# A change to a kernel

A Trainium2 kernel in raw Bass. Each change is traced through the code before it is run; then its result is given, and at the end why.

## The inputs

From the reference program:

~~~python
D_MODEL = 2048
BATCH = 1
SEQ = 256
DEPTH = 1
CHUNK = 64
EPS = 1e-6
S5_GROUPS = 32
S5_GROUP_DIM = 16
S5_WIDTH = S5_GROUPS * S5_GROUP_DIM
S5_STATE = 64
S5_DT_MIN = 1e-3
S5_DT_MAX = 1e-1
HG_HEADS = 6
HG_DK = 128
HG_DV = 128
HG_KEY_WIDTH = HG_HEADS * HG_DK
HG_WIDTH = HG_HEADS * HG_DV
ML_HEADS = 4
ML_DH = 192
ML_WIDTH = ML_HEADS * ML_DH
ML_CONV = 4
MIX_WIDTH = S5_WIDTH + HG_WIDTH + ML_WIDTH
N_BRANCH = 3
FFN_DIM = 5632
FFN_CONV = 3
IN_WIDTHS = (S5_WIDTH,
             HG_KEY_WIDTH, HG_KEY_WIDTH,
             HG_WIDTH, HG_WIDTH,
             ML_WIDTH, ML_WIDTH, ML_WIDTH,
             ML_HEADS, ML_HEADS,
             N_BRANCH * D_MODEL)
IN_TOTAL = 12040
_first_inputs = first_inputs
_narrow_inputs = first_inputs
MLA_HEADS = 8
Q_LORA = 512
KV_LORA = 512
QK_NOPE = 128
QK_ROPE = 64
V_DIM = 128
ROPE_THETA = 10000.0
Q_BLOCK = 128
DIL_HEADS = 8
DIL_DIM = 128
DIL_PATTERNS = ((128, 1), (512, 4), (2048, 16))
DIL_BLOCK = 64
N_BRANCH_2 = 2
def setup_inputs(seed=0):
    out = dict(first_inputs(seed))
    for name, value in second_inputs(seed + 1).items():
        if name != "x":
            out[name + "_2"] = value
    return out
def setup_inputs(seed=0):
    import zlib
    import numpy as np
    out = dict(_drawn_inputs(seed))
    spreads = {}
    factors = {'g_mix_2': 8.0,
     'b_gate_2': 8.0,
     'g_cq_2': 8.0,
     'w_uq_2': 8.0,
     'g_ckv_2': 8.0,
     'w_ukv_2': 6.286,
     'g_q_nope_2': 8.0,
     'g_q_rope_2': 8.0,
     'g_k_nope_2': 8.0,
     'g_k_rope_2': 8.0,
     'g_q_dil_2': 64.0,
     'g_k_dil_2': 64.0,
     'w_o_mla_2': 6.285,
     'g_ffn_2': 29.765}
    for name, (base, spread) in spreads.items():
        noise = np.random.default_rng([zlib.crc32(name.encode()), seed]).standard_normal(out[name].shape)
        drawn = base * np.exp(spread * noise) if base else spread * noise
        out[name] = __import__('jax').numpy.asarray(drawn.astype(out[name].dtype))
    for name, factor in factors.items():
        out[name] = (out[name] * factor).astype(out[name].dtype)
    return out
~~~

## The kernel

This version passes the check below. Parts that the changes do not touch are left out, as marked.

~~~python
from contextlib import ExitStack
import numpy as np
import concourse.bass as bass
from concourse import mybir
F32 = mybir.dt.float32
R32 = mybir.dt.float32r
I32 = mybir.dt.int32
ALU = mybir.AluOpType
ACT = mybir.ActivationFunctionType
AX = mybir.AxisListType
P = 128
T = 256
TB = T // P
D = 2048
KT = D // P
EPS = 1e-6
RING = 4
UNIT = KT * P
AHEAD = 2
# ... lines 20 to 25 left out
ML = 4
ML_DH = 192
ML_TILES = 6
# ... lines 29 to 36 stand in the diff
MASKED = -1e30
TWO_PI = 2 * np.pi
# ... lines 39 to 47 left out
VAT, _n = {}, 0
for _name, _w in VEC:
    VAT[_name] = _n
    _n += _w
VCOLS = _n
# ... lines 53 to 63 left out
        self.sem, self.base, self.i, self.per, self.k = sem, 0, None, 0, 0
    def add(self, n=1):
# ... lines 66 to 71 left out
        self.base, self.k, self.i, self.per = self.base + self.k, 0, i, per
    def leave(self, rounds):
        assert self.k == self.per, (self.k, self.per)
        self.base, self.k, self.i, self.per = self.base + self.per * rounds, 0, None, 0
class Units:
    def __init__(self, landed, rounded, lowered, consumed, drained):
        self.pos = 0
        self.landed, self.rounded, self.lowered, self.consumed, self.drained = (
            [Count(s) for s in sems] for sems in (landed, rounded, lowered, consumed, drained))
    def next(self, drained=True, split=False):
        s = self.pos % RING
        self.pos += 1
        self.landed[s].add(16)
        before, free = self.consumed[s].value(), self.drained[s].value()
        self.consumed[s].add()
        if split:
            self.rounded[s].add()
            self.lowered[s].add()
        if drained:
            self.drained[s].add()
        return s, self.landed[s].value(), before, self.consumed[s].value(), free
# ... lines 93 to 102 left out
    def skip(self, n, drained=True, split=False):
        for _ in range(n):
            self.next(drained, split)
# ... lines 106 to 115 left out
def build(nc, t, out):
    with ExitStack() as ctx:
        def sb(name, shape, dt=F32):
            return ctx.enter_context(nc.sbuf_tensor(name, shape, dt))
        def alias(name, base, shape, at=0):
            return nc.alloc_sbuf_tensor_at(name, shape, R32, offset=base + at * T * 4)
        ring = sb("ring", [P, RING, UNIT])
        ring_base = nc.sbuf_base - RING * UNIT * 4
        xT = sb("xT", [P, KT, T])
        hT = sb("hT", [P, KT, T])
        hT_base = nc.sbuf_base - KT * T * 4
        vec = sb("vec", [P, VCOLS])
# ... lines 128 to 130 left out
        ones = sb("ones", [P, P])
        acol = sb("acol", [P, TB, ML])
        lb = sb("lb", [P, 4, HG])
        s5c = sb("s5c", [P, 16, S5_STATES])
        s5p = sb("s5p", [P, S5_STEPS, 2, S5_STATES])
        small = sb("small", [P, 2, 8])
        xms = sb("xms", [P, T])
        xrs = sb("xrs", [P, T])
        xtmp = sb("xtmp", [P, T])
        ARENA = nc.sbuf_bytes_remaining // 4 // 16 * 16
        arena = sb("arena", [P, ARENA])
        arena_base = nc.sbuf_base - ARENA * 4
        def tiles(at, n):
            assert at + n * T <= ARENA, (at + n * T, ARENA)
            return arena[:, at:at + n * T].rearrange("p (k t) -> p k t", t=T)
        w_low = alias("w_low", ring_base, [P, RING, UNIT])
# ... lines 147 to 153 stand in the diff
        acts_low = alias("acts_low", arena_base, [P, FF_TILES, T], 0)
        acts_high = alias("acts_high", arena_base, [P, FF_TILES, T], 44)
# ... lines 156 to 174 left out
        GA = tiles(W + 32 * T, 4)
# ... lines 176 to 181 stand in the diff
        QN, QR, KN = tiles(66 * T, 8), tiles(74 * T, 4), tiles(78 * T, 8)
        VM = arena[:, 86 * T:94 * T].rearrange("p (b h c) -> p b h c", b=TB, c=P)
        LSQ, LMS, LRS = tiles(78 * T, 4), tiles(82 * T, 1), tiles(83 * T, 1)
        SQ, MS, RS = tiles(94 * T, 8), tiles(102 * T, 8), tiles(110 * T, 8)
# ... lines 186 to 192 left out
        bank = [ctx.enter_context(nc.psum_tensor(f"bank{i}", [P, 2, T], F32)) for i in range(8)]
        bank_row = [b[:].rearrange("p a t -> p (a t)") for b in bank]
        def sem(name):
            return ctx.enter_context(nc.semaphore(name))
# ... lines 197 to 199 left out
        consumed = [sem(f"unit_consumed{s}") for s in range(RING)]
        drained = [sem(f"bank_drained{s}") for s in range(RING)]
        x_landed = [sem(f"x_landed{g}") for g in range(4)]
# ... lines 203 to 205 left out
        factor_turned, mix_done, h_normed = sem("token_factor_turned"), sem("mix_function_done"), sem("h_normalised")
        hmask_landed, band_landed, x_stored = sem("hmask_landed"), sem("band_landed"), sem("x_stored")
        ones_set = sem("ones_set")
# ... lines 209 to 215 stand in the diff
                                                               sem("ml_rows_log"), sem("ml_rows_ready"),
# ... lines 217 to 228 left out
        s5_scaled, s5_tabled = sem("s5_input_scaled"), sem("s5_turns_made")
# ... lines 230 to 237 stand in the diff
        acts_rounded, acts_lowered = sem("acts_rounded"), sem("acts_lowered")
        last_acts_lowered = sem("last_acts_lowered")
        down_drained = [sem(f"down_drained{b}") for b in range(2)]
# ... lines 241 to 243 left out
        block = ctx.enter_context(nc.Block())
# ... lines 245 to 252 stand in the diff
            return pick[:, part, HEADS - 1 - h:2 * HEADS - 1 - h]
        def each_tile(sq, n):
            return [[(picked(k), sq[:, k])] for k in range(n)]
        blk32, ident, causal = cst[:, 0], cst[:, 1], cst[:, 2]
# ... lines 257 to 271 stand in the diff
                 groups=[[(blk32, SQ[:, 0]), (blk32, SQ[:, 1])]]),
            dict(src=QD, sq=SQ, rows=HEADS, groups=each_tile(SQ, HEADS), n=P),
            dict(src=KD, sq=SQ, rows=HEADS, groups=each_tile(SQ, HEADS), n=P),
            dict(src=QN, sq=SQ, rows=HEADS, groups=each_tile(SQ, HEADS), n=P),
# ... lines 276 to 282 stand in the diff
            units = Units(landed, rounded, lowered, consumed, drained)
            gains = VAT["mix_norm"] + KT
            def load_x(g):
                sp.dma_start(xT[:, 4 * g:4 * g + 4], t["xT"][:, 4 * g:4 * g + 4]).then_inc(x_landed[g], 16)
            def load(src, cols=UNIT):
                s, _, before, _, _ = units.next(False)
# ... lines 289 to 357 left out
        def _(pe):
# ... lines 359 to 363 left out
            def mm(o, lhsT, rhs, first=True, last=True):
                return nc.tensor.matmul(o, lhsT, rhs, start=first, stop=last)
# ... lines 366 to 375 left out
            def unit_split(body, bank_used=True):
                s, _, _, _, free = units.next(split=True)
                pe.wait_ge(lowered[s], units.lowered[s].value())
                if bank_used and (not isinstance(free, int) or free > 0):
                    pe.wait_ge(drained[s], free)
                body(s).then_inc(consumed[s], 1)
            def rounds(n, body):
                with pe.Fori(0, n) as i:
                    units.enter(i)
                    for j in range(RING):
                        unit(body)
                units.leave(n)
            def rounds_split(n, body):
                with pe.Fori(0, n) as i:
                    units.enter(i, split=1)
                    for j in range(RING):
                        unit_split(body)
                units.leave(n)
            def mm3(o, s, c, high, low, first, last):
                c = slice(c * P, (c + 1) * P)
# ... lines 396 to 407 stand in the diff
            def merged_out(high, low):
                n = merges[0]
                merges[0] += 1
                def waits(k):
                    pe.wait_ge(merged_lowered, KT * n + k + 1)
                unit_split(project_split(high, low, waits))
# ... lines 414 to 430 stand in the diff
                return last
            def tokens(odd, high, low):
# ... lines 433 to 435 left out
                for q, kept in enumerate(units.token_flags(odd)):
                    s, _, _, _, _ = units.next(kept, True)
                    pe.wait_ge(lowered[s], units.lowered[s].value())
                    for b in range(TB):
# ... lines 440 to 474 stand in the diff
                    parts = [x for parts in n["groups"] for x in parts]
                    for k, (one, sq) in enumerate(parts):
                        last = mm(bank[4][0:HEADS, 0], one, sq, k == 0, k == len(parts) - 1)
                    last.then_inc(norm_summed, 1)
# ... lines 479 to 491 left out
            def rows_back():
# ... lines 493 to 498 stand in the diff
                    units.enter(i, turns=2, drained=0, split=1)
                    for c in down_free:
                        c.enter(i, 1)
                    for b in range(2):
                        pe.wait_ge(down_drained[b], down_free[b].value())
                        down_free[b].add()
                        for q in range(4):
                            s, _, _, _, _ = units.next(False, split=True)
# ... lines 507 to 515 left out
                            last.then_inc(consumed[s], 1)
# ... lines 517 to 525 stand in the diff
                    pe.wait_ge(start_summed, 1)
                    for k in range(4):
# ... lines 528 to 544 stand in the diff
                    last = mm(bank[7][0:ML, g], w_if[:, k, g * ML:(g + 1) * ML], hT[:, k], k == 0, k == KT - 1)
# ... lines 546 to 667 left out
            last.then_inc(consumed[s], 1)
            unit(project)
            Y = [MT[:, U0 + k] for k in range(4)] + [HQ[:, k] for k in range(6)] + [MT[:, O0 + k] for k in range(6)]
            def branches(s):
                for o, lo, hi in ((bank[s][:, 0], 0, 4), (bank[s][:, 1], 4, 10), (bank[4 + s][:, 0], 10, 16)):
                    for k in range(lo, hi):
                        last = mm(o, ring[:, s, k * P:(k + 1) * P], Y[k], k == lo, k == hi - 1)
# ... lines 675 to 693 stand in the diff
            banks_back()
            sum_squares()
# ... lines 696 to 711 left out
            pe.wait_ge(norm_done, 7)
            for j in range(3):
                unit(latent(CQ))
            pe.wait_ge(norm_done, 8)
            for j in range(2):
                unit(latent(CKV))
# ... lines 718 to 723 stand in the diff
                if j in (0, 4):
# ... lines 725 to 765 left out
            def branches2(s):
# ... lines 767 to 769 left out
                        last = mm(bank[s][:, half], ring[:, s, c:c + P], y[:, k], k == 0, k == HEADS - 1)
# ... lines 771 to 782 stand in the diff
        def _(act):
            units = Units(landed, rounded, lowered, consumed, drained)
            chain = Count(act_chain)
            norm = [0]
            A = nc.scalar.activation
            def link(ins):
                ins.then_inc(act_chain, 1)
                chain.add()
                act.wait_ge(act_chain, chain.value())
            def drain(body):
                s, _, _, there, _ = units.next()
                act.wait_ge(consumed[s], there)
                body(s).then_inc(drained[s], 1)
            def rounds(n, body, split=0):
                with act.Fori(0, n) as i:
                    units.enter(i)
                    if split:
                        ahead.enter(i, drained=0, split=1)
                    for j in range(RING):
                        if split:
                            round_weights(UNIT)
                        drain(lambda s: body(s, i * RING + j))
                units.leave(n)
                if split:
                    ahead.leave(n)
            ahead = Units(landed, rounded, lowered, consumed, drained)
            def round_weights(cols):
                s, there, _, _, _ = ahead.next(False, split=True)
                act.wait_ge(landed[s], there)
                A(w_high[:, s, 0:cols], ring[:, s, 0:cols], ACT.Copy).then_inc(rounded[s], 1)
            def round_rounds(n, cols):
                with act.Fori(0, n) as i:
                    ahead.enter(i, drained=0, split=1)
# ... lines 816 to 827 stand in the diff
                    s, _, _, there, _ = units.next(kept, True)
                    if split:
                        round_weights(UNIT)
                act.wait_ge(consumed[s], there)
                for b in range(TB):
                    A(dst[:, b, 4 * g:4 * g + 4].rearrange("p h c -> p (h c)"), bank_row[banks[b]],
                      ACT.Copy, scale=1.0 if factor is None else factor[:, b, 0:1]).then_inc(drained[banks[b]], 1)
# ... lines 835 to 838 left out
            def merge(high, whole):
# ... lines 840 to 845 left out
                for j in range(RING):
                    if j >= RING - AHEAD:
# ... lines 848 to 884 stand in the diff
                act.wait_ge(norm_mean, norm[0])
                if "rows" in n:
                    m, r = xms[0:n["rows"]], xrs[0:n["rows"]]
                else:
                    m, r = ((n[k][:] if n[k] in (xms, xrs) else n[k]) for k in ("ms", "rs"))
                A(r, m, ACT.Sqrt).then_inc(norm_rooted, 1)
# ... lines 891 to 1063 left out
            def feed_forward(convolved):
# ... lines 1065 to 1071 left out
                act.wait_ge(consumed[(units.pos - 1) % RING], units.consumed[(units.pos - 1) % RING].value())
                A(acts_high[:, SPLIT_UP:last], ACTS[:, SPLIT_UP:last], ACT.Copy).then_inc(acts_rounded, 1)
# ... lines 1074 to 1104 stand in the diff
                    A(a, bank[s][:], ACT.Copy)
                    return A(b, bank[4 + s][:], ACT.Copy)
                return body
            def tokens(j):
                def body(s):
                    A(VM[:, 0, 4 * j:4 * j + 4].rearrange("p h c -> p (h c)"), bank_row[s], ACT.Copy)
                    return A(VM[:, 1, 4 * j:4 * j + 4].rearrange("p h c -> p (h c)"), bank_row[4 + s], ACT.Copy)
                return body
# ... lines 1113 to 1162 left out
        def _(dve):
# ... lines 1164 to 1167 left out
            M, ADD, SUB, MAX, MIN = ALU.mult, ALU.add, ALU.subtract, ALU.max, ALU.min
            def link(ins):
                ins.then_inc(dve_chain, 1)
                chain.add()
                dve.wait_ge(dve_chain, chain.value())
            def stt(o, a, s, b, op0=M, op1=M, **kw):
                return V.scalar_tensor_tensor(out=o, in0=a, scalar=s, in1=b, op0=op0, op1=op1, **kw)
            def tt(o, a, b, op=M):
                return V.tensor_tensor(o, a, b, op)
            ahead = Units(landed, rounded, lowered, consumed, drained)
            def lower_weights(cols):
                s, _, _, _, _ = ahead.next(False, split=True)
                dve.wait_ge(rounded[s], ahead.rounded[s].value())
                tt(w_low[:, s, 0:cols], ring[:, s, 0:cols], w_high[:, s, 0:cols].bitcast(F32), SUB)\
                    .then_inc(lowered[s], 1)
            def lower_rounds(n, cols):
                with dve.Fori(0, n) as i:
                    ahead.enter(i, drained=0, split=1)
# ... lines 1186 to 1217 stand in the diff
                one = n["ms"] is xms
                ms, rs = (n["ms"][:], n["rs"][:]) if one else (n["ms"], n["rs"])
# ... lines 1220 to 1224 left out
                last.then_inc(norm_mean, 1)
# ... lines 1226 to 1237 stand in the diff
                norm[0] += 1
                casts[0] += 1
                dve.wait_ge(norm_summed, norm[0])
                ms, rs, tmp = xms[0:n["rows"]], xrs[0:n["rows"]], xtmp[0:n["rows"]]
                V.tensor_scalar(ms, bank[4][0:n["rows"], 0], 1.0 / n["n"], EPS, M, ADD).then_inc(norm_mean, 1)
                dve.wait_ge(norm_rooted, norm[0])
# ... lines 1244 to 1247 left out
                tt(rs, rs, tmp).then_inc(norm_rows, 1)
# ... lines 1249 to 1264 stand in the diff
            def skip(n, kept=True):
                units.skip(n * RING, kept)
            V.memset(ones[:], 1.0).then_inc(ones_set, 1)
            for b in range(2):
                V.memset(small[:, b], 0.0).then_inc(down_drained[b], 1)
# ... lines 1270 to 1578 left out
            def gated(parts):
                def body(i):
                    for j in range(RING):
# ... lines 1582 to 1597 left out
                                    link(last)
# ... lines 1599 to 1607 stand in the diff
                dve.wait_ge(raw_squared, KT * raws[0] + n + 1)
                if n > 1:
                    dve.wait_ge(raw_summed, (KT - 1) * raws[0] + n - 1)
                tt(xms[:], squares[0][:] if n == 1 else xms[:], squares[n % 2][:], ADD).then_inc(raw_summed, 1)
            def residual_raw(gain):
                for n in range(KT):
                    s, _, _, there, free = units.next()
                    lower_weights(UNIT)
# ... lines 1616 to 1632 stand in the diff
                        for q in range(4):
                            s, _, _, there, _ = units.next(False)
                            if cols[4 * b + q]:
                                lower_weights(cols[4 * b + q])
                        dve.wait_ge(consumed[s], there)
# ... lines 1638 to 1647 left out
            def merge(parts):
                body = gated(parts)
                looped(3, (2 * len(parts) - 2) * RING, body)
# ... lines 1651 to 1656 stand in the diff
                def w(c):
                    return vec[:, bass.ds(n * 4 + (VAT["ffn_conv"] + c), 1)]
                x = xtmp[:]
                tt(x, bank[s][:, 0], xrs[:]).then_inc(drained[s], 1)
# ... lines 1661 to 1687 left out
            def feed_forward(made, links):
# ... lines 1689 to 1703 left out
                for part in (slice(SPLIT_UP, FF_TILES - 2), slice(FF_TILES - 2, FF_TILES)):
                    acts.add()
                    dve.wait_ge(acts_rounded, acts.value())
# ... lines 1707 to 1728 stand in the diff
            cos, sin = band[:, 4:5], band[:, 5:6]
            def rope(x1, x2, n):
                c, s = cos.broadcast_to([P, n, T]), sin.broadcast_to([P, n, T])
                a, b, c2 = MS[:, 0:n], MS[:, 2:2 + n], MS[:, 4:4 + n]
# ... lines 1733 to 1790 left out
            down(0)
# ... lines 1792 to 1806 stand in the diff
                    merged.add()
                    pool.wait_ge(merged_rounded, merged.value())
                    c = bass.ds(i, 1)
                    lower(low[:, c], whole[:, c], high[:, c]).then_inc(merged_lowered, 1)
# ... lines 1811 to 1820 left out
            def lower_weights():
                s, _, _, _, _ = ahead.next(False, split=True)
                pool.wait_ge(rounded[s], ahead.rounded[s].value())
                lower(w_low[:, s], ring[:, s], w_high[:, s]).then_inc(lowered[s], 1)
            ahead.skip(22, False, split=True)
            lower_merged(out_high, out_low, G)
# ... lines 1827 to 1833 stand in the diff
            lower_acts()
# ... lines 1835 to 1862 left out
    at = np.cumsum([0, 512, 768, 768, 768, 768, 768, 768, 768, 4, 4])
# ... lines 1864 to 1870 left out
        for n, (_, lo, hi, e) in enumerate(PIECES[h]):
# ... lines 1872 to 1875 left out
    s5c = np.zeros((P, 2, S5_STATES, S5_ROWS), np.float32)
    for part in range(2):
# ... lines 1878 to 1905 left out
    vec = np.zeros((P, VCOLS), np.float32)
# ... lines 1907 to 1967 left out
~~~

## The check

Each version is built for the chip and then run in the instruction-level simulator with its race detector on. The run must end, and the outputs must be finite and agree with the reference within bounds. A version can fail by a data race, a semaphore race, a deadlock, NaN or inf, wrong values, a read of memory that it has not written, or a refusal by the build. The simulator fills memory that was never written with NaN and refuses most reads of bytes that still belong to an earlier tile. The race detector takes semaphore waits and drains, with what follows from them, as order. Queue order serves between TensorE's matmuls and transposes, except in the row-tile case below; on another engine it does not order a compute instruction's write after an earlier compute instruction's read, whatever the distance. It also counts as data races, when nothing orders them, two engines on one PSUM bank and 32-partition quadrant, reads included; two matmuls from different row tiles of one tiling mode into one bank and quadrant; and two Pool instructions in which different Q7 cores both read or both write the same 16 partitions, the cores being counted from each operand's start partition. A wait on an engine's compute instruction covers its earlier compute instructions. Most reads of SBUF or PSUM bytes last written under another tensor's name are refused, padding included.

## Change 1, to the kernel above

~~~diff
--- before.py
+++ after.py
@@ -29,8 +29,7 @@
 FF = 5632
 FF_TILES = FF // P
 DOWN = FF_TILES // 4
-H_GROUPS = [(0, 2), (2, 4), (4, 8), (8, 12), (12, 16)]
-H_POOL = 3
+LATE = 12
 SPLIT_UP = 34
 HEADS = 8
 SLOPES = [2.0 ** -(h + 1) for h in range(HEADS)]
@@ -147,7 +146,13 @@
         w_high = alias("w_high", arena_base, [P, RING, UNIT], 94)
         h_low = alias("h_low", hT_base, [P, KT, T])
         mix_high, mix_low = (alias(f"mix_{n}", arena_base, [P, KT, T], a) for n, a in (("high", 46), ("low", 62)))
-        in2_high, in2_low = (alias(f"in2_{n}", arena_base, [P, KT, T], a) for n, a in (("high", 34), ("low", 50)))
+        in2_early = alias("in2_early", hT_base, [P, 8, 2, T])
+        in2_mid = alias("in2_mid", arena_base, [P, 3, 2, T], 88)
+        in2_next = alias("in2_next", arena_base, [P, 1, 2, T], 126)
+        in2_late = alias("in2_late", arena_base, [P, KT - LATE, 2, T], 44)
+        in2 = [part[:, k] for part, n in ((in2_early, 8), (in2_mid, 3), (in2_next, 1), (in2_late, KT - LATE))
+               for k in range(n)]
+        in2_high, in2_low = [x[:, 0] for x in in2], [x[:, 1] for x in in2]
         out_high, out_low = (alias(f"out_{n}", arena_base, [P, KT, T], a) for n, a in (("high", 28), ("low", 46)))
         out2_high, out2_low = (alias(f"out2_{n}", arena_base, [P, KT, T], a) for n, a in (("high", 18), ("low", 34)))
         up_high = alias("up_high", arena_base, [P, KT, T], 78)
@@ -176,6 +181,8 @@
         powers = arena[:, 90 * T:94 * T].rearrange("p (j n a) -> p j n a", j=4, a=S5_SIDE)
         ACTS = tiles(0, FF_TILES)
         cv = tiles(126 * T, 4)
+        sum2, square2 = arena[:, 128 * T:129 * T], arena[:, 129 * T:130 * T]
+        final_rs, mix2_rs = arena[:, 52 * T:53 * T], arena[:, 53 * T:54 * T]
         P2 = tiles(0, 26)
         VD = arena[:, 26 * T:34 * T].rearrange("p (b h c) -> p b h c", b=TB, c=P)
         G2 = tiles(34 * T, 32)
@@ -209,7 +216,6 @@
         dve_chain, act_chain = sem("dve_chain"), sem("act_chain")
         norm_squared, norm_summed = sem("norm_squared"), sem("norm_summed")
         norm_mean, norm_rooted, norm_done = sem("norm_mean"), sem("norm_rooted"), sem("norm_done")
-        x_squared, x_paired, x_scaled = sem("x_squared"), sem("x_squares_paired"), sem("x_scaled")
         norm_rows, norm_spread = sem("norm_rows_ready"), sem("norm_rows_spread")
         conv_ready, conv_act, qk_ready = sem("ml_conv_ready"), sem("ml_conv_act"), sem("ml_qk_ready")
         if_summed, rows_abs, rows_log, rows_ready, rows_thr = (sem("ml_if_summed"), sem("ml_rows_abs"),
@@ -230,8 +236,8 @@
         s5_pre, s5_gelu = sem("s5_pre"), sem("s5_gelu")
         s5_gate, s5_done = sem("s5_gate"), sem("s5_done")
         silu_pair, ff_done, conv_made = sem("silu_pair"), sem("ff_act_done"), sem("ff_conv_made")
-        h_scaled, h_rounded = sem("h_scaled"), sem("h_rounded")
-        h_lowered_pool, h_lowered_vector = sem("h_lowered_by_pool"), sem("h_lowered_by_vector")
+        x_normed, gains_made = sem("x_normalised"), sem("mix2_gains_made")
+        raw_squared2, raw_summed2 = sem("raw_squared_with_gain"), sem("raw_squares_with_gain_summed")
         merged_rounded, merged_lowered = sem("merged_rounded"), sem("merged_lowered")
         raw_rounded, raw_lowered = sem("raw_rounded"), sem("raw_lowered")
         raw_squared, raw_summed = sem("raw_squared"), sem("raw_squares_summed")
@@ -245,8 +251,6 @@
         def v(name, n=0, rows_=P):
             c = VAT[name] + n
             return vec[0:rows_, c:c + 1]
-        def x_tiles():
-            return [[(ones[:], hT[:, 4 * g + k]) for g in range(4) for k in range(2)]]
         def all_tiles(sq, n):
             return [[(ones[:], sq[:, k]) for k in range(n)]]
         def picked(h, part=0):
@@ -257,15 +261,16 @@
         def spread(h, n):
             return ident[0:n, h:h + 1].broadcast_to([n, P])
         squares = [xrs, xtmp]
+        X_NORM = dict(src=xT, ms=xms, rs=xrs, groups=[None], n=D)
         NORMS = [
-            dict(src=xT, sq=hT, ms=xms, rs=xrs, groups=x_tiles(), n=D),
+            X_NORM,
             dict(src=HH, sq=MSQ, rows=ML, n=ML_DH, groups=[
                 [(picked(h, 1 + a // 64 if b - a < P else 0), MSQ[:, k]) for k, a, b, _ in PIECES[h]]
                 for h in range(ML)]),
             dict(src=HO, sq=HSQ, rows=HG, groups=each_tile(HSQ, HG), n=P),
-            dict(src=xT, sq=hT, ms=xms, rs=xrs, groups=x_tiles(), n=D),
-            dict(src=xT, sq=hT, ms=xms, rs=xrs, groups=x_tiles(), n=D),
-            dict(src=xT, sq=hT, ms=xms, rs=xrs, groups=x_tiles(), n=D),
+            X_NORM,
+            X_NORM,
+            X_NORM,
             dict(src=CQ, sq=LSQ, ms=LMS, rs=LRS, groups=all_tiles(LSQ, 4), n=512),
             dict(src=CKV, sq=LSQ, ms=LMS, rs=LRS, groups=all_tiles(LSQ, 4), n=512),
             dict(src=KR, sq=SQ[:, 0:2], ms=MS[:, 0:1], rs=RS[:, 0:1], n=64,
@@ -276,7 +281,7 @@
             dict(src=QR, sq=SQ[:, 0:4], ms=MS[:, 0:2], rs=RS[:, 0:2], n=64,
                  groups=[[(blk32, SQ[:, g]), (blk32, SQ[:, 2 + g])] for g in range(2)]),
             dict(src=KN, sq=SQ, rows=HEADS, groups=each_tile(SQ, HEADS), n=P),
-            dict(src=xT, sq=hT, ms=xms, rs=xrs, groups=x_tiles(), n=D),
+            X_NORM,
         ]
         @block.sync
         def _(sp):
@@ -396,12 +401,14 @@
                 mm(o, w_high[:, s, c], high, first, False)
                 mm(o, w_high[:, s, c], low, False, False)
                 return mm(o, w_low[:, s, c], high, False, last)
+            def each(x):
+                return [x[:, k] for k in range(KT)]
             def project_split(high, low, waits=None, at=0):
                 def body(s):
                     for k in range(KT):
                         if waits:
                             waits(k)
-                        last = mm3(bank[at + s][:, 0], s, k, high[:, k], low[:, k], k == 0, k == KT - 1)
+                        last = mm3(bank[at + s][:, 0], s, k, high[k], low[k], k == 0, k == KT - 1)
                     return last
                 return body
             merges = [0]
@@ -414,17 +421,6 @@
                 for j in range(3):
                     unit_split(project_split(high, low))
                 rounds_split(3, project_split(high, low))
-            splits = [0]
-            def after_norm(high, low):
-                n = splits[0]
-                splits[0] += 1
-                def waits(k):
-                    for g, (first, _) in enumerate(H_GROUPS):
-                        if k == first and g < H_POOL:
-                            pe.wait_ge(h_lowered_pool, H_POOL * n + g + 1)
-                        elif k == first:
-                            pe.wait_ge(h_lowered_vector, (len(H_GROUPS) - H_POOL) * n + g - H_POOL + 1)
-                unit_split(project_split(high, low, waits))
             def project(s):
                 for k in range(KT):
                     last = mm(bank[s][:, 0], ring[:, s, k * P:(k + 1) * P], hT[:, k], k == 0, k == KT - 1)
@@ -440,35 +436,31 @@
                         o, tok = bank_row[banks[b]], slice(b * P, (b + 1) * P)
                         for j in range(4):
                             k, c = 4 * q + j, slice(512 * j, 512 * (j + 1))
-                            mm(o, high[:, k, tok], w_high[:, s, c], k == 0, False)
-                            mm(o, high[:, k, tok], w_low[:, s, c], False, False)
-                            last = mm(o, low[:, k, tok], w_high[:, s, c], False, k == KT - 1)
+                            mm(o, high[k][:, tok], w_high[:, s, c], k == 0, False)
+                            mm(o, high[k][:, tok], w_low[:, s, c], False, False)
+                            last = mm(o, low[k][:, tok], w_high[:, s, c], False, k == KT - 1)
                     last.then_inc(consumed[s], 1)
             def drained_all():
                 for s, n in units.all_drained():
                     pe.wait_ge(s, n)
             raws = [0]
-            def raw_unit(high, low):
+            def raw_unit(high, low, second=False):
                 n = raws[0]
                 raws[0] += 1
                 def waits(k):
                     pe.wait_ge(raw_lowered, KT * n + k + 1)
                 unit_split(project_split(high, low, waits))
-                norm[0] += 1
                 pe.wait_ge(raw_summed, (KT - 1) * raws[0])
                 mm(bank[4][:, 0], ones[:], xms[:]).then_inc(norm_summed, 1)
-            x_sums, other_sums = [0], [0]
+                norm[0] += 1
+                if second:
+                    pe.wait_ge(raw_summed2, KT - 1)
+                    mm(bank[4][:, 1], ones[:], sum2).then_inc(norm_summed, 1)
+                    norm[0] += 1
+            other_sums = [0]
             def sum_squares():
                 n = NORMS[norm[0]]
                 norm[0] += 1
-                if n["src"] is xT:
-                    x_sums[0] += 4
-                    for k, (one, sq) in enumerate(n["groups"][0]):
-                        if k % 2 == 0:
-                            pe.wait_ge(x_paired, x_sums[0] - 3 + k // 2)
-                        last = mm(bank[4][:, 0], one, sq, k == 0, k == 7)
-                    last.then_inc(norm_summed, 1)
-                    return
                 other_sums[0] += 1
                 pe.wait_ge(norm_squared, other_sums[0])
                 if "rows" in n:
@@ -493,6 +485,11 @@
                 pe.wait_ge(norm_done, norm[0])
             def banks_back():
                 pe.wait_ge(norm_mean, norm[0])
+            def turn_factor():
+                for b in range(TB):
+                    c = slice(b * ML, (b + 1) * ML)
+                    last = mm(bank[RING + 1][:, 1, c], xrs[0:ML, b * P:(b + 1) * P], ident[0:ML, 0:ML])
+                last.then_inc(factor_turned, 1)
             def down(m):
                 pe.wait_ge(acts_lowered, SPLIT_UP * (m + 1))
                 with pe.Fori(0, 8) as i:
@@ -517,9 +514,10 @@
                 units.leave(8)
                 for c in down_free:
                     c.leave(8)
-            unit_split(project_split(mix_high, mix_low, lambda k: pe.wait_ge(start_lowered, k + 1), at=RING))
+            mix_highs, mix_lows = each(mix_high), each(mix_low)
+            unit_split(project_split(mix_highs, mix_lows, lambda k: pe.wait_ge(start_lowered, k + 1), at=RING))
             for j in range(1, RING):
-                unit_split(project_split(mix_high, mix_low, at=RING))
+                unit_split(project_split(mix_highs, mix_lows, at=RING))
                 if j == 2:
                     norm[0] += 1
                     pe.wait_ge(ones_set, 1)
@@ -528,17 +526,15 @@
                         last = mm(bank[RING][:, 1], ones[:], hT[:, k], k == 0, k == 3)
                     last.then_inc(norm_summed, 1)
             for j in range(RING):
-                unit_split(project_split(mix_high, mix_low), bank_used=False)
-            unit_split(project_split(mix_high, mix_low))
+                unit_split(project_split(mix_highs, mix_lows), bank_used=False)
+            unit_split(project_split(mix_highs, mix_lows))
             pe.wait_ge(cst_landed, 48)
             pe.wait_ge(norm_done, 1)
-            for b in range(TB):
-                last = mm(bank[RING + 1][:, 1, b * ML:(b + 1) * ML], xrs[0:ML, b * P:(b + 1) * P], ident[0:ML, 0:ML])
-            last.then_inc(factor_turned, 1)
-            unit_split(project_split(mix_high, mix_low))
+            turn_factor()
+            unit_split(project_split(mix_highs, mix_lows))
             for g in range(3):
-                tokens(g % 2 == 1, mix_high, mix_low)
-            rounds_split(6, project_split(mix_high, mix_low))
+                tokens(g % 2 == 1, mix_highs, mix_lows)
+            rounds_split(6, project_split(mix_highs, mix_lows))
             pe.wait_ge(h_normed, KT)
             for g in range(2):
                 for k in range(KT):
@@ -675,19 +671,23 @@
                 return last
             pe.wait_ge(s5_done, 1)
             rounds(4, branches)
-            merged_out(out_high, out_low)
+            merged_out(each(out_high), each(out_low))
+            up = each(up_high), each(h_low)
             drained_all()
-            raw_unit(up_high, h_low)
+            raw_unit(*up)
             for j in range(3):
-                unit_split(project_split(up_high, h_low))
-            rounds_split(21, project_split(up_high, h_low))
+                unit_split(project_split(*up))
+            rounds_split(21, project_split(*up))
             down(0)
-            sum_squares()
+            for b in range(2):
+                pe.wait_ge(down_drained[b], 1 + KT // 2)
+            raw_unit(in2_high, in2_low, second=True)
+            unit_split(project_split(in2_high, in2_low))
+            rounds_split(2, project_split(in2_high, in2_low))
             banks_back()
-            sum_squares()
-            after_norm(in2_high, in2_low)
-            unit_split(project_split(in2_high, in2_low))
-            rounds_split(6, project_split(in2_high, in2_low))
+            rows_back()
+            turn_factor()
+            rounds_split(4, project_split(in2_high, in2_low))
             tokens(False, in2_high, in2_low)
             sum_squares()
             tokens(True, in2_high, in2_low)
@@ -718,6 +718,7 @@
             for j in range(2):
                 unit(latent_tokens)
             drained_all()
+            pe.wait_ge(h_normed, 2 * KT)
             for j in range(6):
                 sum_squares()
                 unit(project)
@@ -771,12 +772,12 @@
                 return last
             pe.wait_ge(at_kept, 2 * HEADS)
             rounds(4, branches2)
-            merged_out(out2_high, out2_low)
+            merged_out(each(out2_high), each(out2_low))
             drained_all()
-            raw_unit(up_high, h_low)
+            raw_unit(*up)
             for j in range(3):
-                unit_split(project_split(up_high, h_low))
-            rounds_split(21, project_split(up_high, h_low))
+                unit_split(project_split(*up))
+            rounds_split(21, project_split(*up))
             drained_all()
             down(1)
         @block.scalar
@@ -816,12 +817,6 @@
                     for j in range(RING):
                         round_weights(cols)
                 ahead.leave(n)
-            splits = [0]
-            def round_input(high):
-                for g, (a, b) in enumerate(H_GROUPS):
-                    act.wait_ge(h_scaled, len(H_GROUPS) * splits[0] + g + 1)
-                    A(high[:, a:b], hT[:, a:b], ACT.Copy).then_inc(h_rounded, 1)
-                splits[0] += 1
             def tokens(dst, g, split, factor=None):
                 banks = units.token_banks(g % 2 == 1)
                 for kept in units.token_flags(g % 2 == 1):
@@ -848,37 +843,45 @@
                         round_weights(UNIT)
                     round_merged(3 * RING + j, high, whole)
             raws = [0]
+            def square_raw(n):
+                if n >= 2:
+                    act.wait_ge(raw_summed, (KT - 1) * raws[0] + max(n - 2, 1))
+                A(squares[n % 2][:], xT[:, n], ACT.Square).then_inc(raw_squared, 1)
             def round_raw(gain):
-                base = raws[0]
-                raws[0] += 1
                 norm[0] += 1
                 for n in range(KT):
                     round_weights(UNIT)
                     s, _, _, _, free = units.next()
                     act.wait_ge(drained[s], free + 1)
                     A(up_high[:, n], xT[:, n], ACT.Copy, scale=v(gain, n)).then_inc(raw_rounded, 1)
+                    square_raw(n)
+                raws[0] += 1
+            def round_down_raw():
+                def high(n):
+                    A(in2_high[n], xT[:, n], ACT.Copy, scale=s5c[:, 0, n:n + 1]).then_inc(raw_rounded, 1)
+                act.wait_ge(gains_made, 1)
+                for n in range(KT):
+                    for q in range(4):
+                        s, _, _, there, _ = units.next(False)
+                        round_weights(DOWN * P if 4 * n + q + AHEAD < 4 * KT else UNIT)
+                        if n == KT - 1 and q == 0:
+                            act.wait_ge(consumed[s], there)
+                            for k in range(LATE, KT - 1):
+                                high(k)
+                    act.wait_ge(down_drained[n % 2], 1 + n // 2 + 1)
+                    if n < LATE or n == KT - 1:
+                        high(n)
+                    square_raw(n)
                     if n >= 2:
-                        act.wait_ge(raw_summed, (KT - 1) * base + max(n - 2, 1))
-                    A(squares[n % 2][:], xT[:, n], ACT.Square).then_inc(raw_squared, 1)
+                        act.wait_ge(raw_summed2, n - 1)
+                    A(square2 if n else sum2, xT[:, n], ACT.Square, scale=v("final_norm", n)).then_inc(raw_squared2, 1)
+                raws[0] += 1
             def skip(n, turns=1, kept=True):
                 units.skip(n * RING * turns, kept)
             def square():
                 n = NORMS[norm[0]]
                 norm[0] += 1
-                if norm[0] > 1:
-                    if norm[0] - 1 == 5:
-                        act.wait_ge(norm_summed, 5)
-                    else:
-                        act.wait_ge(norm_done, norm[0] - 1)
-                if n["src"] is xT:
-                    for g in range(4):
-                        c = slice(4 * g, 4 * g + 4)
-                        if norm[0] == 1:
-                            act.wait_ge(x_landed[g], 16)
-                        if norm[0] - 1 == 5:
-                            act.wait_ge(x_scaled, g + 1)
-                        A(hT[:, c], xT[:, c], ACT.Square).then_inc(x_squared, 1)
-                    return
+                act.wait_ge(norm_done, norm[0] - 1)
                 A(n["sq"], n["src"], ACT.Square).then_inc(norm_squared, 1)
             def root():
                 n = NORMS[norm[0] - 1]
@@ -1074,31 +1077,25 @@
                 act.wait_ge(ff_done, acts.value())
                 A(acts_high[:, last:], ACTS[:, last:], ACT.Copy).then_inc(acts_rounded, 1)
             feed_forward(True)
-            round_rounds(15, DOWN * P)
+            round_down_raw()
             for j in range(2):
-                round_weights(DOWN * P)
-            for j in range(AHEAD):
                 round_weights(UNIT)
-            skip(16, kept=False)
-            for b in range(2):
-                act.wait_ge(down_drained[b], 1 + KT // 2)
-            square()
-            root()
-            square()
-            root()
-            round_input(in2_high)
-            rounds(6, lambda s, n: A(P2[:, bass.ds(n, 1)], bank[s][:, 0:1], ACT.Copy), split=1)
-            for j in (24, 25):
+                norm[0] += 1
+                root()
+            round_rounds(5, UNIT)
+            for j in range(4):
                 round_weights(UNIT)
-                drain(lambda s: A(P2[:, j], bank[s][:, 0], ACT.Copy))
+            units.skip(26)
             drained_all()
             square()
-            tokens(VD, 0, True)
+            act.wait_ge(factor_turned, 2)
+            link(A(acol[:], bank[RING + 1][:, 1, 0:TB * ML].rearrange("p (b h) -> p b h", h=ML), ACT.Copy))
+            tokens(VD, 0, True, acol)
             root()
             for j in range(2):
                 round_weights(UNIT)
             square()
-            tokens(VD, 1, False)
+            tokens(VD, 1, False, acol)
             root()
             def two_banks(a, b):
                 def body(s):
@@ -1186,32 +1183,8 @@
                     for j in range(RING):
                         lower_weights(cols)
                 ahead.leave(n)
-            splits = [0]
-            def normalise_split(gain, high, low):
-                rs = reciprocal_root()
-                for k in range(KT):
-                    last = stt(hT[:, k], xT[:, k], v(gain, k), rs)
-                    if k + 1 in [b for _, b in H_GROUPS]:
-                        last.then_inc(h_scaled, 1)
-                for g in range(H_POOL, len(H_GROUPS)):
-                    c = slice(*H_GROUPS[g])
-                    dve.wait_ge(h_rounded, len(H_GROUPS) * splits[0] + g + 1)
-                    last = tt(low[:, c], hT[:, c], high[:, c].bitcast(F32), SUB)
-                    last.then_inc(h_lowered_vector, 1)
-                dve.wait_ge(h_lowered_pool, H_POOL * (splits[0] + 1))
-                splits[0] += 1
-                V.tensor_copy(xtmp[:, 0:1], rs[:, 0:1]).then_inc(norm_done, 1)
-            paired = [0]
-            def pair(g):
-                paired[0] += 1
-                dve.wait_ge(x_squared, paired[0])
-                tt(hT[:, 4 * g:4 * g + 2], hT[:, 4 * g:4 * g + 2], hT[:, 4 * g + 2:4 * g + 4], ADD)\
-                    .then_inc(x_paired, 1)
             def reciprocal_root():
                 n = NORMS[norm[0]]
-                if n["src"] is xT and norm[0] == 4:
-                    for g in range(4):
-                        pair(g)
                 norm[0] += 1
                 dve.wait_ge(norm_summed, norm[0])
                 G_ = len(n["groups"])
@@ -1226,12 +1199,12 @@
                 dve.wait_ge(norm_rooted, norm[0])
                 refine(ms, rs, xtmp[:] if one else n["sq"][:, 0:G_])
                 return rs
-            def refine(ms, rs, tmp):
+            def refine(ms, rs, tmp, to=None):
                 link(V.reciprocal(rs, rs))
                 link(tt(tmp, ms, rs))
                 link(tt(tmp, tmp, rs))
                 link(V.tensor_scalar(tmp, tmp, -0.5, 1.5, M, ADD))
-                link(tt(rs, rs, tmp))
+                link(tt(rs if to is None else to, rs, tmp))
             casts = [0]
             def row_factors():
                 n = NORMS[norm[0]]
@@ -1249,16 +1222,6 @@
                 dve.wait_ge(norm_spread, casts[0])
             def factor(h):
                 return bank[4 + h // 2][:, h % 2]
-            def final_norm():
-                rs = reciprocal_root()
-                for k in range(KT):
-                    last = stt(xT[:, k], xT[:, k], v("final_norm", k), rs)
-                    if k % 4 == 3:
-                        last.then_inc(x_scaled, 1)
-                        if k > 3:
-                            pair(k // 4 - 1)
-                pair(3)
-                V.tensor_copy(xtmp[:, 0:1], rs[:, 0:1]).then_inc(norm_done, 1)
             def drained_all():
                 for s, n in units.all_drained():
                     dve.wait_ge(s, n)
@@ -1599,9 +1562,9 @@
                         last.then_inc(drained[s], 1)
                 return body
             raws = [0]
-            def lower_raw(n, gain):
+            def lower_raw(n, high, low, gain):
                 dve.wait_ge(raw_rounded, KT * raws[0] + n + 1)
-                stt(h_low[:, n], xT[:, n], v(gain, n), up_high[:, n].bitcast(F32), M, SUB).then_inc(raw_lowered, 1)
+                stt(low, xT[:, n], gain, high.bitcast(F32), M, SUB).then_inc(raw_lowered, 1)
             def sum_raw(n):
                 if n == 0:
                     return
@@ -1616,17 +1579,41 @@
                     dve.wait_ge(consumed[s], there)
                     tt(xT[:, n], xT[:, n], bank[s][:, 0], ADD).then_inc(drained[s], 1)
                     if n:
-                        lower_raw(n - 1, gain)
+                        lower_raw(n - 1, up_high[:, n - 1], h_low[:, n - 1], v(gain, n - 1))
                         sum_raw(n - 1)
                     if n == KT - 1:
                         dve.wait_ge(drained[s], free + 1)
-                lower_raw(KT - 1, gain)
+                lower_raw(KT - 1, up_high[:, KT - 1], h_low[:, KT - 1], v(gain, KT - 1))
                 sum_raw(KT - 1)
                 raws[0] += 1
             def raw_root():
                 rs = reciprocal_root()
                 V.tensor_copy(xtmp[:, 0:1], rs[:, 0:1]).then_inc(norm_done, 1)
                 dve.wait_ge(norm_done, norm[0])
+            def sum_raw2(n):
+                if n:
+                    dve.wait_ge(raw_squared2, n + 1)
+                    if n > 1:
+                        dve.wait_ge(raw_summed2, n - 1)
+                    tt(sum2, sum2, square2, ADD).then_inc(raw_summed2, 1)
+            def down_raw():
+                def low(n):
+                    lower_raw(n, in2_high[n], in2_low[n], s5c[:, 0, n:n + 1])
+                for n in range(KT):
+                    b = n % 2
+                    for q in range(4):
+                        s, _, _, there, _ = units.next(False)
+                        lower_weights(DOWN * P if 4 * n + q + AHEAD < 4 * KT else UNIT)
+                        if n == KT - 1 and q == 1:
+                            for k in range(LATE, KT - 1):
+                                low(k)
+                    dve.wait_ge(consumed[s], there)
+                    tt(xT[:, n], xT[:, n], bank[4 + b][:, 0], ADD).then_inc(down_drained[b], 1)
+                    if n < LATE or n == KT - 1:
+                        low(n)
+                    sum_raw(n)
+                    sum_raw2(n)
+                raws[0] += 1
             def down(after):
                 def turn(i, cols):
                     for b in range(2):
@@ -1651,6 +1638,8 @@
                 ahead.skip(units.pos + RING - ahead.pos, False)
                 body(None)
             merge([(G, 0, 0, 0), (G, 16, 0, 1), (G, 32, 4, 0)])
+            c2, c3 = VAT["final_norm"], VAT["g_mix"]
+            tt(s5c[:, 0], vec[:, c2:c2 + KT], vec[:, c3:c3 + KT]).then_inc(gains_made, 1)
             residual_raw("ffn_norm")
             pairs, convs, acts = Count(silu_pair), Count(conv_made), Count(acts_rounded)
             def convolved(n, half, o, s):
@@ -1707,22 +1696,47 @@
                     tt(acts_low[:, part], ACTS[:, part], acts_high[:, part].bitcast(F32), SUB)\
                         .then_inc(last_acts_lowered, 1)
             feed_forward(convolved, 10)
-            down(UNIT)
-            for b in range(2):
-                dve.wait_ge(down_drained[b], 1 + KT // 2)
-            final_norm()
-            dve.wait_ge(norm_done, 5)
-            normalise_split("g_mix", in2_high, in2_low)
-            lower_rounds(6, UNIT)
+            dve.wait_ge(gains_made, 1)
+            down_raw()
+            base = units.pos
+            lower_weights(UNIT)
+            norm[0] += 1
+            dve.wait_ge(norm_summed, norm[0])
+            V.tensor_scalar(xms[:], bank[4][:, 0], 1.0 / D, EPS, M, ADD).then_inc(norm_mean, 1)
+            lower_weights(UNIT)
+            dve.wait_ge(norm_rooted, norm[0])
+            refine(xms[:], xrs[:], xtmp[:], to=final_rs)
+            V.tensor_copy(xtmp[:, 0:1], final_rs[:, 0:1]).then_inc(norm_done, 1)
+            norm[0] += 1
+            dve.wait_ge(norm_summed, norm[0])
+            link(tt(xms[:], final_rs, final_rs))
+            link(stt(xms[:], bank[4][:, 1], 1.0 / D, xms[:], M, M))
+            V.tensor_scalar(xms[:], xms[:], EPS, None, ADD).then_inc(norm_mean, 1)
+            lower_weights(UNIT)
+            dve.wait_ge(norm_rooted, norm[0])
+            refine(xms[:], xrs[:], xtmp[:], to=mix2_rs)
+            link(tt(xrs[:], final_rs, mix2_rs))
+            V.tensor_copy(xtmp[:, 0:1], xrs[:, 0:1]).then_inc(norm_done, 1)
+            IN2 = 26
+            for u in range(IN2):
+                while ahead.pos - base < min(IN2, max(u + AHEAD + 1, 5)):
+                    lower_weights(UNIT)
+                s, _, _, there, _ = units.next()
+                dve.wait_ge(consumed[s], there)
+                tt(P2[:, u], bank[s][:, 0], xrs[:]).then_inc(drained[s], 1)
+                if 6 <= u < 6 + KT:
+                    k = u - 6
+                    stt(xT[:, k], xT[:, k], v("final_norm", k), final_rs).then_inc(x_normed, 1)
             ahead.skip(8, False, split=True)
-            skip(6)
-            units.skip(2)
             drained_all()
             for src, gain in ((CQ, "g_cq"), (CKV, "g_ckv")):
                 rs = reciprocal_root()
                 for k in range(4):
                     last = stt(src[:, k], src[:, k], v(gain, k), rs[:, 0])
                 last.then_inc(norm_done, 1)
+            dve.wait_ge(x_normed, KT)
+            for k in range(KT):
+                stt(hT[:, k], xT[:, k], v("g_mix", k), mix2_rs).then_inc(h_normed, 1)
             units.skip_tokens(2)
             units.skip(7)
             drained_all()
@@ -1792,15 +1806,9 @@
         @block.gpsimd
         def _(pool):
             ahead = Units(landed, rounded, lowered, consumed, drained)
-            splits, merged, acts = [0], Count(merged_rounded), Count(acts_rounded)
+            merged, acts = Count(merged_rounded), Count(acts_rounded)
             def lower(low, whole, high):
                 return nc.gpsimd.tensor_tensor(low, whole, high.bitcast(F32), ALU.subtract)
-            def lower_input(high, low):
-                for g in range(H_POOL):
-                    c = slice(*H_GROUPS[g])
-                    pool.wait_ge(h_rounded, len(H_GROUPS) * splits[0] + g + 1)
-                    lower(low[:, c], hT[:, c], high[:, c]).then_inc(h_lowered_pool, 1)
-                splits[0] += 1
             def lower_merged(high, low, whole):
                 with pool.Fori(0, KT) as i:
                     merged.enter(i, 1)
@@ -1827,7 +1835,6 @@
             for n, split in ((24, True), (2 + 24 + 2 + 24 + 2 + 16, False), (16 + 88 + 64 + 26, True)):
                 ahead.skip(n, False, split)
             lower_acts()
-            lower_input(in2_high, in2_low)
             for j in range(8):
                 lower_weights()
             lower_merged(out2_high, out2_low, G2)
~~~

### Trace

1. Hunks in order.
- Constants: `H_GROUPS` and `H_POOL` go, `LATE = 12` comes.
- Aliases: `in2_early` on hT's bytes (16 T), `in2_mid` at arena 88 to 94, `in2_next` at 126 to 128, `in2_late` at 44 to 52. `in2_high` and `in2_low` become lists.
- Arena views: `sum2` 128, `square2` 129, `final_rs` 52, `mix2_rs` 53.
- Semaphores: `x_squared`, `x_paired`, `x_scaled` and the `h_*` family go; `x_normed`, `gains_made`, `raw_squared2` and `raw_summed2` come.
- `NORMS`: the xT entries share `X_NORM`.
- PE: lists in `project_split` and `tokens`; `raw_unit(second=True)` adds a matmul into `bank[4][:, 1]`; `turn_factor` is reused; the second input projection starts on raw x; a wait for `h_normed` 2*KT is added.
- ACT: `square_raw` and `round_down_raw` are new, VD takes `acol`, P2 drains leave ACT.
- DVE: `gains_made`, `down_raw`, two inline norms, P2 drains, final x and hT.
- Pool: `lower_input` goes.

2. Are the new ranges disjoint from live data? `w_high` starts at 94 and spans RING*UNIT = 8192 words = 32 T, so it ends at 126. `in2_mid` ends at 94 and `in2_next` starts at 126. `acts_low` is 0 to 44 and `acts_high` 44 to 88. Only `in2_late` (44 to 52) meets data that the down product still reads. `sum2` and `square2` fit the old `cv` range of 126 to 130.

3. Is `in2_late` written too soon? At n = 15, q = 0, ACT does `act.wait_ge(consumed[s], there)` and then `high(12..14)`. That unit's consumption comes after PE has used the first 11 of the 44 activation tiles for the last output tile (`DOWN` = 11), provided the elided body takes them in order of q. Tiles 44 to 52 hold the first eight `acts_high` tiles, so they are free. DVE's `low(k)` waits for `raw_rounded` 16+k+1, which follows ACT's wait. For n = 15 both engines wait for the last drain or unit first. The rounding order is 0..11, 12, 13, 14, 15, matching the counts 17 to 32.

4. Does `round_down_raw` wait in a circle? At n = 0, ACT needs `down_drained[0]` at 2: one from the memset and one from DVE's first add. DVE's add needs `consumed`, whose weights ACT rounded two units ahead. At n = 7, ACT needs `down_drained[1]` at 1+3+1 = 5, and DVE has made the additions for 1, 3, 5 and 7 plus the memset, which is 5. At n = 15 it needs 9, again met. PE's own requirement, `down_drained[b]` at 1 + 8 = 9, agrees. No cycle appears.

5. The square buffers. ACT writes `sum2` at n = 0 and `square2` at n = 1 without a `raw_summed2` wait; at n = 2 it waits for 1, at n = 15 for 14. DVE's `sum_raw2(n)` waits for `raw_squared2` n+1, and makes 15 increments in all. PE waits for `raw_summed2` at KT-1 = 15, which can be met only by the last. The `raw_summed` numbers are 15*1 + max(n-2, 1) on ACT and 30 on PE, consistent with the first round's 15.

6. Gains: `tt(s5c[:, 0], ...)` has 16 columns, S5_STATES being 32*64/128 = 16. ACT and DVE both wait for `gains_made`. The S5 code that reads s5c before is left out, so its ordering is not judged.

7. Now the norm counts. Before the second raw unit, `norm_summed` has received 1 (start), 2 and 3 (HH, HO) and 4 (first raw unit). In the second raw unit PE issues:
`pe.wait_ge(raw_summed, 30)`; `mm(bank[4][:, 0], ones[:], xms[:]).then_inc(norm_summed, 1)`, giving 5; `pe.wait_ge(raw_summed2, KT - 1)`; `mm(bank[4][:, 1], ones[:], sum2).then_inc(norm_summed, 1)`, giving 6.

8. DVE, after `down_raw()`, lowers one weight unit, sets `norm[0]` to 5, and runs `dve.wait_ge(norm_summed, 5)` followed by `V.tensor_scalar(xms[:], bank[4][:, 0], 1.0 / D, EPS, M, ADD).then_inc(norm_mean, 1)`. Value 5 stands for the first matmul only. Is the second matmul ordered against this read? From DVE to PE, the latest thing PE has awaited is `raw_summed2` 15, incremented inside `down_raw` before the read. The lowered weights for this first unit also precede it. From PE to DVE, the wait for 6 comes only after the tensor_scalar. `banks_back()`, which waits for `norm_mean`, sits after `rounds_split(2, ...)`, far behind the second matmul. Nothing between the two matmuls waits for `norm_mean` 5.

9. Do the different halves save it? `bank[4][:, 0]` and `bank[4][:, 1]` are two 1 KiB halves of one 2 KiB bank, on all 128 partitions. The Trainium skill's PSUM page says a TensorE write and a VectorE read on one bank and quadrant collide even at disjoint columns, and that guarding is by bank and quadrant. So PE's write of half 1 and DVE's read of half 0 are an unordered pair, on every schedule as far as semaphores go. In the removed code, `sum_squares()`, `banks_back()`, `sum_squares()` put the `norm_mean` wait exactly between the two sums; the change drops it from between them.

10. `has_written`: the second matmul clears the bank's bits, but each group is a single matmul, so the data in half 0 stays. The numbers themselves would be right without a collision.

11. Norm algebra: the first factor r is from sum x^2. The second mean is r^2 * sum (g x)^2 / D + EPS, and P2 is scaled by r*r2, with raw inputs multiplied by final_norm*g_mix. That matches the two norms in sequence. `refine` takes xms and xrs, with ACT's root after `norm_mean` 5 and 6.

12. Weight lookahead: `ahead.pos - base` starts at 2, and three more lowers bring it to 5. ACT rounds units 2 and 3 before its roots and unit 4 in `round_rounds(5, UNIT)` after the second, whose `norm_mean` precedes DVE's third lower. PE's unit 4 needs u = 0 drained, which DVE does after the second norm without needing that unit. No deadlock. The later hT writes follow the CKV sum, which PE seems to issue after `tokens(True, ...)`.

13. Weighing: the bank 4 conflict follows from printed lines and holds whatever the elided parts say. No deadlock, missing write or illegal operand was found ahead of it. The forecast is a data race: PE writing `bank[4][:, 1]` against DVE's read of `bank[4][:, 0]`.

Verdict before the run: it fails with a data race (chance of passing: 5 in 100).

### Result

The version failed with a data race.

~~~text
PsumBankConflict: PSUM bank conflict (core 0): DVE READ(bank4) and the earlier PE WRITE(bank4) both use PSUM bank 4, partitions 0-31, and nothing orders them: the earlier instruction is PE instruction #10443 and engine DVE is only synchronized with PE instructions through #10442.
Prior Instruction I-4224 :  PE Matmult wait:S[raw_squares_with_gain_summed]>=15 out=[dt.float32@bank4_set+256:[[512, 128], [1, 256]]] in=[dt.float32@arena_set+32768:[[34208, 128], [1, 256]], dt.float32@ones_set:[[128, 128], [1, 128]]] start_tensor_calc=True stop_tensor_calc=True tile_size=(128, 128) tile_position=(0, 0)  update:S[norm_summed]++1
Current Instruction I-11042 : DVE TensorScalarPtr wait:S[norm_summed]>=5 out=[dt.float32@xms_set:[[256, 128], [1, 256]]] in=[dt.float32@bank4_set:[[512, 128], [1, 256]], 0.00048828125, 0.000001] op0=AluOpType.mult reverse0=False op1=AluOpType.add reverse1=False apply_transpose=False is_tensor_scalar_addr=False is_scalar_tensor_tensor=False is_tensor_tensor_scan=False negate_second_output=False  update:S[norm_mean]++1
~~~

## Trying a fix

Steps 8 and 9 found it. PE #10443 is I-4224, the `sum2` matmul behind `raw_summed2` 15; I-11042 is DVE's first `V.tensor_scalar`, whose wait for `norm_summed` 5 covers PE only through #10442. That read needs the count of 6.

~~~diff
--- before.py
+++ after.py
@@ -1702,5 +1702,5 @@
             lower_weights(UNIT)
             norm[0] += 1
-            dve.wait_ge(norm_summed, norm[0])
+            dve.wait_ge(norm_summed, norm[0] + 1)
             V.tensor_scalar(xms[:], bank[4][:, 0], 1.0 / D, EPS, M, ADD).then_inc(norm_mean, 1)
             lower_weights(UNIT)
~~~

Both bank 4 matmuls now precede either DVE read, and PE's next write there comes behind `banks_back()`. The second matmul needs only `raw_summed2` 15, all made in `down_raw`, so no circle arises; its start flag leaves half 0's data. The second wait for 6 is met already. What remains is a hidden fault in the later hT rewrite, the factor transfer or the numeric bounds, which left-out lines keep partly open. Chance of passing: 82 in 100.

The patched version passed the check.

The run confirms that waiting for 6 removes the conflict and that no second fault follows in the simulator; the patched version was not run on a chip. It cures the fault, giving up only the overlap of the second matmul with DVE's first `V.tensor_scalar`. The later wait for 6 is now redundant. A PE wait for `norm_mean` 5 before the second matmul would also serve by the printed code.

## Why change 1 failed

The deciding rule is the PSUM page's: accesses of two engines are guarded by bank and 32-partition quadrant, so disjoint columns do not help. Before the change, the `banks_back()` between the two `sum_squares()` calls kept the second sum's matmuls behind DVE's read of the first sum.

On a chip (not run) an overlap in time raises `PSUM_COLLISION` and can return wrong data, as the PSUM page measured for disjoint columns too.

The trace in hindsight. The forecast was right, by the real cause; steps 8 and 9 decided it.

Step 12 is false in "ACT rounds units 2 and 3 before its roots": the loop calls `round_weights(UNIT)` and `root()` in turn, so unit 3 is rounded after the first root. Its no-deadlock finding survives, since `norm_mean` 5 precedes DVE's second lower.

Step 3 assumed the order of tiles in the left-out body of `down`, step 6 took `S5_STATES` from an unprinted line, and step 12 guessed where the CKV sum stands. The pass of the patched version shows no fault from them in the simulator, and no more than that.

To carry over. When a wait between two matmuls into one PSUM bank is removed, check that the second matmul is still ordered after the read of the first result, that the reader also waits for the second matmul, or that the two accesses use different banks or different quadrants; separate halves of a bank are not enough.
